# A change to a kernel

A Trainium2 kernel in Tile for eight cores. Each change is traced through the code before it is run; then its result is given, and at the end why.

## The inputs

From the reference program:

~~~python
D_MODEL = 1024
BATCH = 1
SEQ = 256
DEPTH = 2
N_SELF = DEPTH // 2
N_CROSS = DEPTH - N_SELF
N_DENSE = (DEPTH + 1) // 2
N_MOE = DEPTH // 2
CONV_WIDTH = 3
N_HEADS = 16
HEAD_DIM = D_MODEL // N_HEADS
BLOCK_Q = 128
D_FF = 2816
D_FF_EXPERT = 2816
N_EXPERTS = 8
TOP_K = 2
RMS_EPS = 1e-6
kernel_name = "yoco_shortconv_stickbreaking_moe"
_drawn_inputs = setup_float32
def setup_float32(seed: int = 0) -> dict:
    key = jax.random.key(0)
    ks = jax.random.split(key, 16)
    f32 = jnp.float32
    d = D_MODEL
    def nrm(k, shape, fan_in):
        return jax.random.normal(k, shape, f32) * (fan_in ** -0.5)
    def gain(k, shape):
        return 1.0 + 0.02 * jax.random.normal(k, shape, f32)
    return {
        "x": jax.random.normal(ks[0], (BATCH, SEQ, d), f32),
        "g_mix": gain(ks[1], (DEPTH, d)),
        "g_ffn": gain(ks[2], (DEPTH, d)),
        "g_final": gain(ks[3], (d,)),
        "a_w_in": nrm(ks[4], (N_SELF, d, 3 * d), d),
        "a_conv_w": nrm(ks[5], (N_SELF, CONV_WIDTH, d), CONV_WIDTH),
        "a_w_out": nrm(ks[6], (N_SELF, d, d), d),
        "g_kv": gain(ks[7], (d,)),
        "w_kv": nrm(ks[8], (d, 2 * d), d),
        "b_w_q": nrm(ks[9], (N_CROSS, d, d), d),
        "b_w_o": nrm(ks[10], (N_CROSS, d, d), d),
        "ffn_w_gu": nrm(ks[11], (N_DENSE, d, 2 * D_FF), d),
        "ffn_w_down": nrm(ks[12], (N_DENSE, D_FF, d), D_FF),
        "moe_w_router": nrm(ks[13], (N_MOE, d, N_EXPERTS), d),
        "moe_w_gu": nrm(ks[14], (N_MOE, N_EXPERTS, d, 2 * D_FF_EXPERT), d),
        "moe_w_down": nrm(ks[15], (N_MOE, N_EXPERTS, D_FF_EXPERT, d), D_FF_EXPERT),
    }
def setup_float32(seed=0):
    import zlib
    import numpy as np
    out = dict(_drawn_inputs(seed))
    spreads = {}
    factors = {}
    for name, (base, spread) in spreads.items():
        noise = np.random.default_rng([zlib.crc32(name.encode()), seed]).standard_normal(out[name].shape)
        drawn = base * np.exp(spread * noise) if base else spread * noise
        out[name] = __import__('jax').numpy.asarray(drawn.astype(out[name].dtype))
    for name, factor in factors.items():
        out[name] = (out[name] * factor).astype(out[name].dtype)
    return out
def setup_inputs():
    return {k: jnp.asarray(v).astype(jnp.bfloat16) for k, v in setup_float32(0).items()}
~~~

## The kernel

This version passes the check below. Parts that the changes do not touch are left out, as marked.

~~~python
import math
from contextlib import ExitStack
import numpy as np
import concourse.bass as bass
from concourse import mybir
F32 = mybir.dt.float32
BF = mybir.dt.bfloat16
U32 = mybir.dt.uint32
AF = mybir.ActivationFunctionType
ALU = mybir.AluOpType
AX = mybir.AxisListType
CORES = ("core_a", "core_b", "hbm")
G = [list(range(8))]
NEG = -1.0e30
SPC = 16.0
LNEXP = "natural_log_exp_and_others"
def input_shard_spec():
    return {
        "a_w_out": (None, None, CORES),
        "a_conv_w": (None, None, CORES),
        "b_w_q": (None, None, CORES),
        "b_w_o": (None, None, CORES),
        "ffn_w_down": (None, CORES, None),
        "moe_w_router": (None, CORES, None),
        "moe_w_gu": (None, CORES, None, None),
        "moe_w_down": (None, CORES, None, None),
        "g_ffn": (None, CORES),
    }
def kernel(tc, ins, outs):
# ... lines 30 to 47 left out
    ):
        keep = tc.keep_in_program_order
        def table(name):
            tc.keep_in_program_order(nc.scalar.preload_act_table_set(name))
        pid = nc.sync.partition_id()
        bufs = [ap.tile([128, 8, 256], BF, name="recv%d" % i) for i in range(2)]
        strecv = ap.tile([72, 256], F32, name="strecv")
# ... lines 55 to 58 left out
        hops = []
        def half(t, j):
            return t.rearrange("q (i j) -> q j i", j=2)[:, j]
        def psum(name):
            return pp.tile([128, 512], F32, name=name, tag="mm")
        def aux(name):
            return pq.tile([128, 512], F32, name=name, tag="aux", bufs=2)
        stream = []
        def wload(dst, src, ahead=3.3):
# ... lines 68 to 72 left out
            for p, c in reversed(stream):
                if flying + c > ahead:
                    tc.add_manual_dep(d.ins, p.ins.name, sync_dep, reason="pace")
# ... lines 76 to 80 left out
        xt = ap.tile([128, 2, 1024], BF, name="xt", tag="xt")
        nc.sync.dma_start(out=xt[:, 0, :], in_=x[0:128, :])
        nc.scalar.dma_start(out=xt[:, 1, :], in_=x[128:256, :])
        gst = ap.tile([8, 128], BF, name="gst")
        nc.scalar.dma_start(out=gst[:], in_=ins["g_mix"][0].rearrange("(k p) -> k p", p=128))
        gst2 = ap.tile([5, 128], BF, name="gst2")
# ... lines 87 to 89 left out
        onesb = ap.tile([128, 128], BF, name="onesb")
        nc.vector.memset(onesb[:], 1.0)
        ones512 = onesb[:].unsqueeze(1).broadcast_to([128, 4, 128])
        def warm(n):
            d = pq.tile([128, 512], F32, name="warm", tag="warm")
            for _ in range(n):
                tc.keep_in_program_order(
                    nc.tensor.matmul(d[:].rearrange("p (a b) -> p a b", a=4), onesb[:], ones512, start=True, stop=True)
                )
        warm(6)
        win = wp.tile([128, 8, 3, 128], BF, name="win")
# ... lines 101 to 105 left out
        wout = wp.tile([128, 8, 128], BF, name="wout")
        osrc = ins["a_w_out"][0].rearrange("(p k) c -> p k c", p=128)
        wload(wout[:].rearrange("p k c -> p (k c)"), osrc.rearrange("p k c -> p (k c)"))
        wfg = wp.tile([128, 8, 2, 352], BF, name="wfg")
# ... lines 110 to 114 left out
        wfd = wp.tile([128, 3, 1024], BF, name="wfd")
# ... lines 116 to 119 left out
        wkv = wp.tile([128, 8, 2, 128], BF, name="wkv")
        ksrc = ins["w_kv"].rearrange("(p k) (t c) -> p k t c", p=128, t=2)
        wq = wp.tile([128, 8, 128], BF, name="wq")
        qsrc = ins["b_w_q"][0].rearrange("(p k) c -> p k c", p=128)
        wo = wp.tile([128, 8, 128], BF, name="wo")
# ... lines 125 to 131 left out
        mgu = wp.tile([128, 8, 5632], BF, name="mgu")
# ... lines 133 to 140 left out
        mdn = {}
        for g, parts in enumerate(
            ((("md0", 22),), (("md1", 22),), (("win", 12), ("wout", 4), ("wfd", 6)), (("wfd", 6), ("wkv", 8), ("wq", 4), ("wo", 4)))
        ):
            k0 = 0
            for tag, n in parts:
                if (g, tag) == (3, "wfd"):
                    off = 6
                else:
                    off = 0
                    t = wp.tile([128, 12 if tag == "wfd" else n, 256], BF, name="mdn_" + tag, tag=tag)
# ... lines 152 to 163 left out
        def tri(name, dt, fill, keep, base, cm, step, op):
            t = ap.tile([128, 128], dt, name=name)
            nc.gpsimd.memset(t[:], keep)
            nc.gpsimd.affine_select(
                out=t[:], in_=t[:], compare_op=op, fill=fill, base=base, pattern=[[step, 128]], channel_multiplier=cm
            )
            return t
        identb = tri("identb", BF, 0.0, 1.0, 0, 1, -1, ALU.is_equal)
        identf = tri("identf", F32, 0.0, 1.0, 0, 1, -1, ALU.is_equal)
        onesf = ap.tile([128, 128], F32, name="onesf")
        nc.vector.memset(onesf[:], 1.0)
        nones = ap.tile([128, 128], BF, name="nones")
        nc.vector.memset(nones[:], -1.0)
        mean8 = ap.tile([8, 128], F32, name="mean8")
        nc.vector.memset(mean8[:], 1.0 / 1024)
        identz = ap.tile([128, 384], BF, name="identz")
# ... lines 180 to 183 left out
        mask3 = ap.tile([128, 384], BF, name="mask3")
        nc.vector.memset(mask3[:], 0.0)
        utri = tri("utri", BF, 0.0, 1.0, 0, -1, 1, ALU.is_gt)
        iot = ap.tile([128, 256], BF, name="iot")
        nc.gpsimd.iota(iot[:], pattern=[[1, 256]], base=0, channel_multiplier=0, allow_small_or_imprecise_dtypes=True)
        gkq = ap.tile([128, 2, 8], BF, name="gkq")
        wr = ap.tile([128, 8], BF, name="wr")
        gfr = ap.tile([1, 128], BF, name="gfr")
        gfq = ap.tile([32, 1024], BF, name="gfq")
        ecol = ap.tile([128, 1], F32, name="ecol")
        sel = ap.tile([72, 9], F32, name="sel")
# ... lines 195 to 205 left out
        spb = ap.tile([128, 1], F32, name="spb")
        nc.vector.memset(spb[:], math.exp(-SPC))
        eps = ap.tile([128, 1], F32, name="eps")
        nc.vector.memset(eps[:], 1e-6)
        def rstd_of(dst, mean, scale=1.0):
            nc.scalar.activation(dst, mean, AF.Ln, scale=scale, bias=eps[: dst.shape[0], :])
            nc.scalar.activation(dst, dst, AF.Exp, scale=-0.5)
        wl = ap.tile([128, 9], F32, name="wl")
        nc.vector.memset(wl[:], 0.0)
        on9 = ap.tile([128, 9], BF, name="on9")
        nc.vector.memset(on9[:], 0.0)
        nc.vector.memset(on9[:, 8:9], 1.0)
        ssq0 = ap.tile([128, 2], F32, name="ssq0")
        junk = ap.tile([128, 1024], BF, name="junk", tag="ys")
        hT = ap.tile([128, 8, 256], BF, name="hT", tag="b4")
        tps = []
        for j in range(2):
            tp = pp.tile([128, 8, 128], BF, name="tp", tag="mm")
# ... lines 224 to 226 left out
        gps = pq.tile([128, 1024], BF, name="gps", tag="aux", bufs=2)
        nc.tensor.transpose(gps[:, 0:8], gst[:], identb[0:8, 0:8])
        warm(4)
        gv = ap.tile([128, 8], F32, name="gv")
# ... lines 231 to 246 left out
        rs0 = ap.tile([128, 2], F32, name="rs0")
        rstd_of(rs0[:], ssq0[:], 1.0 / 1024)
        dg = ap.tile([128, 2, 128], F32, name="dg", tag="dg")
# ... lines 250 to 252 left out
        for t in range(3):
# ... lines 254 to 257 left out
            if t == 0:
# ... lines 259 to 262 left out
                gps2 = pq.tile([128, 1024], BF, name="gps2", tag="aux", bufs=2)
                nc.tensor.transpose(gps2[:, 0:5], gst2[:], identb[0:5, 0:5])
                gv2 = ap.tile([128, 5], F32, name="gv2")
                nc.scalar.copy(gv2[:], gps2[:, 0:5])
        rbq = ap.tile([128, 256], F32, name="rbq", tag="g1", bufs=2)
        nc.scalar.activation(rbq[:], psb[:, 0:256], AF.Square)
        rb0 = ap.tile([128, 256], F32, name="rb0", tag="rb", bufs=2)
        nc.scalar.copy(rb0[:], psb[:, 0:256])
        t1 = ap.tile([128, 256], F32, name="t1", tag="g1", bufs=2)
        u = ap.tile([128, 258], F32, name="u")
# ... lines 273 to 275 left out
        cv = ap.tile([128, 256], F32, name="cv", tag="u1", bufs=2)
# ... lines 277 to 279 left out
        t3 = ap.tile([128, 256], F32, name="t3", tag="sg", bufs=2)
        nc.vector.tensor_mul(t3[:], pin[2][:, 0:256], rb0[:])
        ym = ap.tile([128, 256], BF, name="ym", tag="mine", bufs=2)
        nc.vector.tensor_mul(ym[:], cv[:], t3[:])
        def send(dst, mine, rows=None, a2a=False, perm=False):
            sem = free_sems.pop(0)
            if perm:
                kw = dict(repeat="R (a b) f -> S (R a) b f", sizes={"b": 8})
            elif a2a:
                kw = dict(rearrange="R p S f -> S p R f")
            elif rows:
                kw = dict(repeat="R p f -> S (R p) f")
            else:
                kw = dict(repeat="R p f -> S p R f")
            cc.remote_dma_broadcast_einops(dst, mine, remote_sem=sem, **kw)
            return sem, dst
        def land(*sent):
            for sem, dst in sent:
                cc.wait_inc(sem, 16, acquire=[dst])
        def recv():
            hops.append(0)
            return bufs[len(hops) % 2]
        def stat_row(name, xT):
            sq = ap.tile([128, 256], BF, name="sq", tag="sq")
            nc.scalar.activation(sq[:], xT, AF.Square)
            p = aux("pst")
            nc.tensor.matmul(p[0:1, 0:256], onesb[:, 0:1], sq[:], start=True, stop=True)
            st = ap.tile([9, 256], F32, name=name, tag="st", bufs=2)[0:1, :]
            nc.scalar.copy(st, p[0:1, 0:256])
            return st
        def bcast_rstd(name, lhsT, st):
            p = aux("pbc")
            nc.tensor.matmul(p[:, 0:256], lhsT, st, start=True, stop=True)
            rb = ap.tile([128, 256], F32, name=name, tag="rb", bufs=2)
            rstd_of(rb[:], p[:, 0:256])
            return rb
# ... lines 316 to 318 left out
        sent = send(yall[:], ym[:], perm=True)
        p = psum("po")
        pid_p = nc.tensor.partition_id()
        for j in range(2):
            nc.tensor.matmul(
# ... lines 324 to 326 left out
                start=(j == 0),
                stop=False,
            )
        warm(12)
        land(sent)
        for k in range(8):
            nc.tensor.matmul(p[:, 0:256], wout[:, k, :], yall[:, k, :], start=False, stop=(k == 7))
        x1g = ap.tile([128, 256], BF, name="x1g", tag="mine", bufs=2)
        nc.vector.tensor_scalar_mul(x1g[:], p[:, 0:256], gv2[:, 3:4])
        h1, s1 = recv(), strecv[0:8, :]
        sent = send(h1[:], x1g[:])
        warm(3)
        st1 = stat_row("st1", p[:, 0:256])
        x1T = ap.tile([128, 256], F32, name="x1T", tag="xT", bufs=2)
        x1i = nc.vector.tensor_copy(x1T[:], p[:, 0:256])
        sent_st = send(s1, st1, 1)
        warm(6)
        land(sent, sent_st)
        with tc.issue_after(x1i.ins):
            e16 = ap.tile([128, 16], F32, name="e16")
            nc.vector.tensor_reduce(e16[:], identf[:].rearrange("p (r m) -> p m r", r=8), AX.X, ALU.add)
            selj = ap.tile([128, 2, 32], BF, name="selj")
            nc.gpsimd.memset(selj[:], 0.0)
            for j in range(2):
                nc.vector.tensor_copy(selj[:, j, :].rearrange("q (p i) -> q i p", i=2)[:, j], e16[:])
            rmask = ap.tile([128, 8], F32, name="rmask")
            nc.vector.tensor_scalar(rmask[:], iot[:, 0:8], ecol[:], None, ALU.is_equal)
        aT = ap.tile([128, 3, 256], BF, name="aT", tag="aT")
        for m in range(3):
            c0, c1 = m * 128, min(352, m * 128 + 128)
            w = c1 - c0
            pg = psum("pg")
            for k in range(8):
                nc.tensor.matmul(pg[:w, 0:256], wfg[:, k, 0, c0:c1], h1[:, k, :], start=(k == 0), stop=(k == 7))
            pu = psum("pu")
            for k in range(8):
                nc.tensor.matmul(pu[:w, 0:256], wfg[:, k, 1, c0:c1], h1[:, k, :], start=(k == 0), stop=(k == 7))
# ... lines 364 to 366 left out
            g1 = ap.tile([128, 256], F32, name="g1", tag="g1", bufs=2)
            sg = ap.tile([128, 256], F32, name="sg", tag="sg", bufs=2)
            u1 = ap.tile([128, 256], F32, name="u1", tag="u1", bufs=2)
# ... lines 370 to 373 left out
        dpart = ap.tile([128, 8, 256], BF, name="dpart", tag="b4")
        for m2 in range(4):
            p = psum("pd")
            for i in range(2):
                m = m2 * 2 + i
                for k in range(3):
                    w = 96 if k == 2 else 128
                    nc.tensor.matmul(
                        p[:, i * 256 : (i + 1) * 256],
# ... lines 383 to 386 left out
                    )
            dst = dpart[:, 2 * m2 : 2 * m2 + 2, :].rearrange("p a b -> p (a b)")
            if m2 % 2 == 0:
                nc.vector.tensor_copy(dst, p[:])
            elif m2 == 3:
                nc.vector.tensor_copy(dst[:, 0:224], p[:, 0:224])
                nc.scalar.copy(dst[:, 224:512], p[:, 224:512])
            else:
                nc.scalar.copy(dst, p[:])
        table(LNEXP)
        dall = recv()
        sent = send(dall[:], dpart[:], a2a=True)
        warm(9)
        gkf = ap.tile([128, 2, 8], F32, name="gkf")
        keep(nc.vector.tensor_scalar_mul(gkf[:, 0], gkq[:, 0], 1.0))
# ... lines 402 to 405 left out
        keep(nc.vector.tensor_scalar_mul(wl[:, 0:8], wr[:], gv2[:, 4:5]))
        p = psum("px2")
        nc.tensor.matmul(p[:, 0:256], identf[:], x1T[:], start=True, stop=False)
        land(sent)
        for k in range(8):
            nc.tensor.matmul(p[:, 0:256], identb[:], dall[:, k, :], start=False, stop=(k == 7))
        x2b = ap.tile([128, 256], BF, name="x2b", tag="mine", bufs=2)
        nc.vector.tensor_copy(x2b[:], p[:, 0:256])
        h2, s2 = recv(), strecv[0:8, :]
        sent = send(h2[:], x2b[:], perm=True)
        warm(3)
        st2 = stat_row("st2", p[:, 0:256])
        x2T = ap.tile([128, 256], F32, name="x2T", tag="xT", bufs=2)
        nc.vector.tensor_copy(x2T[:], p[:, 0:256])
        sent_st = send(s2, st2, 1)
        pgf = aux("pgf")
        nc.tensor.matmul(pgf[:, 0:128], onesb[0:1, :], gfr[:], start=True, stop=True)
        gf1 = ap.tile([128, 128], BF, name="gf1")
        nc.scalar.copy(gf1[:], pgf[:, 0:128])
        warm(4)
        land(sent, sent_st)
        za = [psum("z0"), psum("z1")]
        for z in za:
            nc.tensor.matmul(z[:, 0:384], identb[:], mask3[:], start=True, stop=False)
        pk = psum("pk")
        for k in range(8):
            nc.tensor.matmul(pk[:, 0:256], wkv[:, k, 0, :], h2[:, k, :], start=(k == 0), stop=(k == 7))
        rb2 = bcast_rstd("rb2", mean8[:], s2)
        kT = ap.tile([128, 256], BF, name="kT")
        nc.vector.tensor_mul(kT[:], pk[:, 0:256], rb2[:])
        pqr = psum("pqr")
        for k in range(8):
            nc.tensor.matmul(pqr[:, 0:256], wq[:, k, :], h2[:, k, :], start=(k == 0), stop=(k == 7))
        qT = ap.tile([128, 256], BF, name="qT")
        nc.vector.tensor_mul(qT[:], pqr[:, 0:256], rb2[:])
        for h in range(2):
            sl = slice(h * 64, h * 64 + 64)
            z = za[h]
            nc.tensor.matmul(z[:, 0:256], kT[sl, 0:128], qT[sl, :], start=False, stop=False)
            zl = nc.tensor.matmul(z[:, 256:384], kT[sl, 128:256], qT[sl, 128:256], start=False, stop=True)
        ptk = aux("ptk")
        for j in range(2):
            nc.tensor.matmul(
                ptk[:, j : j + 1], s2[:, j * 128 : (j + 1) * 128], mean8[:, 0:1], start=True, stop=True
            )
        pv = psum("pv")
        with tc.issue_after(zl.ins):
            for j in range(2):
                for k in range(8):
# ... lines 455 to 460 left out
                    )
            warm(3)
        sps = []
        for h in range(2):
            ab = ap.tile([128, 384], F32, name="ab", tag="ab", bufs=2)
            nc.vector.tensor_scalar_min(ab[:], za[h][:, 0:384], SPC)
            sps.append(ab)
        for ab in sps:
            keep(nc.scalar.activation(ab[:], ab[:], AF.Exp))
        for ab in sps:
            keep(nc.scalar.activation(ab[:], ab[:], AF.Ln, scale=math.exp(-SPC), bias=spb[:]))
        rt2 = ap.tile([128, 2], F32, name="rt2")
        rstd_of(rt2[:], ptk[:, 0:2])
        for h in range(2):
            sp = ap.tile([128, 384], BF, name="sp", tag="sp", bufs=2)
            nc.vector.scalar_tensor_tensor(sp[:], za[h][:, 0:384], SPC, sps[h][:], ALU.max, ALU.add)
            sps[h] = sp
        vv = ap.tile([128, 2, 128], BF, name="vv")
        for j in range(2):
            nc.vector.tensor_scalar_mul(vv[:, j, :], pv[:, j * 128 : (j + 1) * 128], rt2[:, j : j + 1])
        po = [aux("poh"), aux("poh")]
        omine = ap.tile([128, 256], BF, name="omine", tag="mine", bufs=2)
        ats = []
        for h in range(2):
            z, sp = za[h], sps[h]
            nc.tensor.matmul(z[:, 0:256], ntri[:], sp[:, 0:256], start=False, stop=True, skip_group_check=True)
            nc.tensor.matmul(z[:, 128:256], nones[:], sp[:, 256:384], start=False, stop=True, skip_group_check=True)
            nc.tensor.matmul(z[:, 256:384], ntri[:], sp[:, 256:384], start=False, stop=True, skip_group_check=True)
            at = ap.tile([128, 384], BF, name="at", tag="at", bufs=2)
            nc.scalar.activation(at[:], z[:, 0:384], AF.Exp)
            ats.append(at)
        for h in range(2):
            sl = slice(h * 64, h * 64 + 64)
            nc.tensor.matmul(po[0][sl, 0:128], vv[:, 0, sl], ats[h][:, 0:128], start=True, stop=True)
            nc.tensor.matmul(po[1][sl, 0:128], vv[:, 0, sl], ats[h][:, 128:256], start=True, stop=False)
            pol = nc.tensor.matmul(po[1][sl, 0:128], vv[:, 1, sl], ats[h][:, 256:384], start=False, stop=True)
        nc.scalar.copy(omine[:, 0:128], po[0][:, 0:128])
        nc.vector.tensor_copy(omine[:, 128:256], po[1][:, 0:128])
        oall = recv()
        sent = send(oall[:], omine[:], perm=True)
        p = psum("pwo")
        nc.tensor.matmul(p[:, 0:256], identf[:], x2T[:], start=True, stop=False)
        pt = [psum("pwt") for _ in range(2)]
        for j in range(2):
            nc.tensor.matmul(pt[j][:, 0:128], half(x2T[:], j), identf[:], start=True, stop=False)
        with tc.issue_after(pol.ins):
            warm(10)
        land(sent)
        for k in range(8):
            nc.tensor.matmul(p[:, 0:256], wo[:, k, :], oall[:, k, :], start=False, stop=(k == 7))
        x3T = ap.tile([128, 256], F32, name="x3T", tag="sg", bufs=2)
        nc.vector.tensor_copy(x3T[:], p[:, 0:256])
        sq3 = ap.tile([128, 256], BF, name="sq3", tag="sq")
        nc.scalar.activation(sq3[:], p[:, 0:256], AF.Square)
        pl = aux("pl")
        for j in range(2):
            for k in range(8):
                keep(nc.tensor.matmul(pt[j][:, 0:128], half(oall[:, k], j), wo[:, k, :], start=False, stop=(k == 7)))
            if j == 0:
                keep(nc.tensor.matmul(pl[0:9, 0:256], wl[:], x3T[:], start=True, stop=False))
        x3g = ap.tile([128, 2, 128], BF, name="x3g", tag="mine", bufs=2)
        x3t = ap.tile([128, 256], F32, name="x3t")
        for j in range(2):
            nc.vector.tensor_mul(x3g[:, j, :], pt[j][:, 0:128], gf1[:])
        nc.tensor.matmul(pl[0:9, 0:256], on9[:], sq3[:], start=False, stop=True)
        st3 = ap.tile([9, 256], F32, name="st3", tag="st", bufs=2)
        st3i = nc.scalar.copy(st3[:], pl[0:9, 0:256])
        for j in range(2):
            with tc.issue_after(st3i.ins):
                nc.scalar.copy(x3t[:, j * 128 : (j + 1) * 128], pt[j][:, 0:128])
        x3m = ap.tile([128, 4, 2, 2, 128], BF, name="x3m", tag="x3m")
        for r in range(8):
            nc.gpsimd.tensor_scalar(
                x3m[:, r // 2, :, r % 2, :],
                x3t[:].rearrange("p (j d) -> p j d", j=2),
# ... lines 536 to 541 left out
        sent = send(h3[:], x3g[:].rearrange("p j d -> p (j d)"))
        warm(7)
        land(sent_st, sent)
        pr = aux("pr")
        for j in range(2):
            nc.tensor.matmul(pr[:, j * 16 : j * 16 + 9], half(s3, j), sel_l, start=True, stop=True)
        warm(4)
        m8 = ap.tile([128, 2, 8], F32, name="m8")
        i8 = ap.tile([128, 2, 8], U32, name="i8")
        for j in range(2):
            nc.vector.max(m8[:, j, :], pr[:, j * 16 : j * 16 + 8])
        for j in range(2):
            nc.vector.max_index(i8[:, j, :], m8[:, j, :], pr[:, j * 16 : j * 16 + 8])
        rt3 = ap.tile([128, 2], F32, name="rt3")
        rstd_of(rt3[:], pr[:, 0:32].rearrange("p (j e) -> p j e", j=2)[:, :, 8])
        eq = ap.tile([128, 2, 2], F32, name="eq")
        nc.vector.tensor_scalar(eq[:], i8[:, :, 0:2], ecol[:], None, ALU.is_equal)
        selb = ap.tile([128, 2], BF, name="selb")
        nc.vector.tensor_add(selb[:], eq[:, :, 0], eq[:, :, 1])
        ppos = aux("ppos")
        nc.tensor.matmul(ppos[:, 2:3], onesb[:], selb[:, 0:1], start=True, stop=False)
        nc.tensor.matmul(ppos[:, 2:3], onesb[:], selb[:, 1:2], start=False, stop=True)
        nc.tensor.matmul(ppos[:, 0:1], utri[:], selb[:, 0:1], start=True, stop=True)
        nc.tensor.matmul(ppos[:, 1:2], utri[:], selb[:, 1:2], start=True, stop=False)
        nc.tensor.matmul(ppos[:, 1:2], onesb[:], selb[:, 0:1], start=False, stop=True)
        warm(4)
        cnti = ap.tile([1, 2], mybir.dt.int32, name="cnti")
        nc.vector.tensor_scalar(cnti[:, 0:1], ppos[0:1, 2:3], 64.0, None, ALU.max)
        n_pe = nc.tensor.value_load(cnti[0:1, 0:1], min_val=64, max_val=256)
        sr = [nc.tensor.shape_register(i) for i in range(3)]
        ms = [nc.tensor.move_shape([sr[0]], [[(1, n_pe)]])]
        n_ac = nc.scalar.value_load(cnti[0:1, 0:1], min_val=64, max_val=256)
        sra = [nc.scalar.shape_register(i) for i in range(3)]
        past = (n_ac - 1) >> 7
        msa = [
            nc.scalar.move_shape([sra[0]], [[(1, n_ac), (256, 2)]]),
            nc.scalar.move_shape([sra[1]], [[(1, past * 127 + 1), (128, 2)]]),
            nc.scalar.move_shape([sra[2]], [[(1, past * 255 + 1)]]),
        ]
        rsel = ap.tile([128, 2], F32, name="rsel")
        nc.vector.tensor_mul(rsel[:], rt3[:], selb[:])
        Pm = ap.tile([128, 2, 256], BF, name="Pm", tag="ab", bufs=2)
        for j in range(2):
            pm = nc.vector.tensor_scalar(
                Pm[:, j, :], iot[:], ppos[:, j : j + 1], rsel[:, j : j + 1], ALU.is_equal, ALU.mult
            )
        with tc.issue_after(pm.ins):
            n_dv = nc.vector.value_load(cnti[0:1, 0:1], min_val=64, max_val=256)
            srd = [nc.vector.shape_register(i) for i in range(2)]
            msd = nc.vector.move_shape(srd, [[(1, n_dv)], [(1, n_dv), (256, 2)]])
        def dcopy(i, out, in_):
            d = nc.vector.tensor_copy(out.shape_from_register(srd[i]), in_.shape_from_register(srd[i]))
            tc.add_manual_dep(d.ins, msd.ins.name, nosync, reason="shape")
            return d
        def dact(out, in_, func, i=0):
            d = nc.scalar.activation(out.shape_from_register(sra[i]), in_.shape_from_register(sra[i]), func)
            tc.add_manual_dep(d.ins, msa[i].ins.name, nosync, reason="shape")
            return d
        def dmm(i, out, lhsT, rhs, **kw):
            d = nc.tensor.matmul(out.shape_from_register(sr[i]), lhsT, rhs.shape_from_register(sr[i]), **kw)
            tc.add_manual_dep(d.ins, ms[i].ins.name, nosync, reason="shape")
            return d
        hs = ap.tile([128, 8, 256], BF, name="hs", tag="xt")
        for r2 in range(4):
            pgt = psum("pgt")
            for r in range(2):
                for j in range(2):
                    dmm(
                        0,
                        pgt[:, r * 256 : (r + 1) * 256],
                        h3[:, r2 * 2 + r, j * 128 : (j + 1) * 128],
                        Pm[:, j, :],
                        start=(j == 0),
                        stop=(j == 1),
                    )
            dst = hs[:, r2 * 2 : r2 * 2 + 2, :].rearrange("p a b -> p (a b)")
            if r2 % 2 == 0:
                hsv = dcopy(1, dst, pgt[:])
            else:
                hsa = dact(dst, pgt[:], AF.Copy)
        with tc.issue_after(hsv.ins), tc.issue_after(hsa.ins):
            pos = ap.tile([128, 2], F32, name="pos")
            nc.vector.tensor_copy(pos[:], ppos[:, 0:2])
            dd = ap.tile([128, 2], F32, name="dd")
            nc.vector.tensor_sub(dd[:], m8[:, :, 1], m8[:, :, 0])
            nc.vector.tensor_mul(dd[:], dd[:], rt3[:])
            ex = ap.tile([128, 2], F32, name="ex")
            nc.scalar.activation(ex[:], dd[:], AF.Exp)
            w1 = ap.tile([128, 2], F32, name="w1")
            nc.vector.tensor_scalar_add(w1[:], ex[:], 1.0)
            nc.vector.reciprocal(w1[:], w1[:])
            w2 = ap.tile([128, 2], F32, name="w2")
            nc.vector.tensor_mul(w2[:], ex[:], w1[:])
            gate = ap.tile([128, 2], F32, name="gate")
# ... lines 636 to 638 left out
            PG = ap.tile([128, 2, 256], BF, name="PG", tag="ab", bufs=2)
# ... lines 640 to 644 left out
        ea = wp.tile([128, 22, 256], BF, name="ea", tag="wfg")
        sgs, ups = [], []
        for i in range(2):
            sgs.append(ap.tile([128, 512], BF, name="sgm", tag="sg", bufs=2))
            ups.append(ap.tile([128, 512], BF, name="upm", tag="g1", bufs=2))
            keep(nc.gpsimd.memset(sgs[i][:], 0.0))
            keep(nc.gpsimd.memset(ups[i][:], 0.0))
        for mm in range(0, 22, 2):
            pg = psum("pg")
            pu = psum("pu")
            for i in range(2):
                m = mm + i
                for p, o in ((pg, 0), (pu, 2816)):
                    for k in range(8):
                        last = dmm(
                            0,
                            p[:, i * 256 : (i + 1) * 256],
                            mgu[:, k, o + m * 128 : o + (m + 1) * 128],
                            hs[:, k, :],
                            start=(k == 0),
                            stop=(k == 7),
                        )
            sg, up = sgs[mm // 2 % 2], ups[mm // 2 % 2]
            dact(sg[:], pg[:], AF.Silu)
            dcopy(1, up[:], pu[:])
            nc.vector.tensor_mul(ea[:, mm : mm + 2, :].rearrange("p a b -> p (a b)"), up[:], sg[:])
        with tc.issue_after(last.ins):
            past_pe = (n_pe - 1) >> 7
            ms.append(nc.tensor.move_shape([sr[1]], [[(1, past_pe * 255 + 1)]]))
            ms.append(nc.tensor.move_shape([sr[2]], [[(1, past_pe * 127 + 1)]]))
        PGT = ap.tile([128, 2, 256], BF, name="PGT")
        table(LNEXP)
        yT = ap.tile([128, 8, 256], BF, name="yT", tag="b4")
        keep(nc.gpsimd.memset(yT[:], 0.0))
        ys = ap.tile([128, 2, 1024], BF, name="ys", tag="ys")
        yp = ap.tile([128, 4, 512], BF, name="yp", tag="xt")
        KT = 18
        py = {}
        def down(g, k0, k1, end=22):
            for k in range(k0, k1):
                for i in range(2):
                    db = g * 2 + i
                    if k == 0:
                        py[db] = psum("py")
                    keep(
                        dmm(
                            0,
                            py[db][:, 0:256],
                            mdn[g, k][:, i * 128 : i * 128 + 128],
                            ea[:, k, :],
                            start=(k == 0),
                            stop=(k == end - 1),
                        )
                    )
                    if k == end - 1:
                        dcopy(0, yT[:, db, :], py[db][:, 0:256])
        def turn(g):
            tp = pq.tile([128, 2, 128], BF, name="tpy", tag="aux", bufs=2)
            tq = pq.tile([128, 2, 128], F32, name="tqy", tag="aux", bufs=2)
            for i in range(2):
                keep(nc.tensor.transpose(tp[:, i, :], yT[:, g * 2 + i, 0:128], identb[:]))
            for i in range(2):
                keep(dmm(2, tq[:, i, :], yT[:, g * 2 + i, 128:256], identb[:], start=True, stop=True))
            gs = slice(g * 256, g * 256 + 256)
            nc.vector.tensor_copy(ys[:, 0, gs], tp[:].rearrange("p a b -> p (a b)"))
            dact(ys[:, 1, gs], tq[:].rearrange("p a b -> p (a b)"), AF.Copy, 1)
        def turn_gates():
            pgT = pq.tile([128, 1024], BF, name="pgT", tag="warm")
            for h in range(2):
                for j in range(2):
                    keep(
                        nc.tensor.transpose(
                            pgT[:, h * 256 + j * 128 : h * 256 + (j + 1) * 128],
                            PG[:, j, h * 128 : (h + 1) * 128],
                            identb[:],
                        )
                    )
            nc.scalar.copy(PGT[:].rearrange("p a b -> p (a b)"), pgT[:, 0:512])
        def open3():
            ps = []
            for j in range(2):
                p = psum("pc")[:, 0:256]
                keep(nc.tensor.matmul(p, identb[:], x3m[:, 3, j].rearrange("p h c -> p (h c)"), start=True, stop=True))
                ps.append(p)
            return ps
        def combine(g, parts=None):
            gs = slice(g * 256, g * 256 + 256)
            if g < 3:
                whole = psum("pc")
                parts = [whole[:, 0:256], whole[:, 256:512]]
            for j in range(2):
                p = parts[j]
                ts = slice(j * 128, j * 128 + 128)
                keep(
                    nc.tensor.matmul(p, PGT[:, 0, ts], ys[:, 0, gs], start=(g < 3), stop=True, skip_group_check=True)
                )
                keep(dmm(1, p, PGT[:, 1, ts], ys[:, 1, gs], start=False, stop=True, skip_group_check=True))
            if g == 3:
                nc.vector.tensor_copy(yp[:, g, 0:256], parts[0])
                nc.scalar.copy(yp[:, g, 256:512], parts[1])
            else:
                nc.vector.tensor_tensor(yp[:, g, :], whole[:], x3m[:, g].rearrange("p j h c -> p (j h c)"), ALU.add)
        tick = ap.tile([1, 1], F32, name="tick")
        yr = recv()[:].rearrange("p a b -> p (a b)")
        sent = []
        def deliver(g0, g1, behind=None):
            dst = yr[:, g0 * 512 : g1 * 512]
            sem = free_sems.pop(0)
            src = yp[:, g0:g1, :].rearrange("p g f -> p (g f)")
            with ExitStack() as after:
                if behind is not None:
                    gate_op = keep(nc.gpsimd.memset(tick[:], 0.0))
                    tc.add_manual_dep(gate_op.ins, behind.ins.name, sync_dep, reason="order")
                    after.enter_context(tc.issue_after(gate_op.ins))
                cc.remote_dma_broadcast_einops(dst, src, remote_sem=sem, rearrange="R (S p) f -> S (R p) f")
            sent.append((sem, dst))
        eat = []
        eg = ap.tile([128, 22 - KT, 256], BF, name="eg")
        def turn_acts():
            tpe = pq.tile([128, 2, 128 * (22 - KT)], BF, name="tpe", tag="warm")
            for h in range(2):
                for k in range(KT, 22):
                    o = (k - KT) * 128
                    keep(nc.tensor.transpose(tpe[:, h, o : o + 128], ea[:, k, h * 128 : (h + 1) * 128], identb[:]))
            for h in range(2):
                t = ap.tile([128, 128 * (22 - KT)], BF, name="eat", tag="ab", bufs=2)
                (nc.scalar.copy if h else nc.vector.tensor_copy)(t[:], tpe[:, h])
                eat.append(t)
        def gather_acts():
            for m in range(0, 22 - KT, 2):
                pe = psum("pe")
                for i in range(2):
                    o = (m + i) * 128
                    p = pe[:, i * 256 : i * 256 + 256]
                    keep(
                        nc.tensor.matmul(
                            p, eat[0][:, o : o + 128], PGT[:, 0, :], start=True, stop=True, skip_group_check=True
                        )
                    )
                    keep(
                        dmm(
                            1, p, eat[1][:, o : o + 128], PGT[:, 1, :], start=False, stop=True, skip_group_check=True
                        )
                    )
                (nc.scalar.copy if m else nc.vector.tensor_copy)(
                    eg[:, m : m + 2, :].rearrange("p a b -> p (a b)"), pe[:]
                )
        def down_tokens(k0, k1, parts):
            for k in range(k0, k1):
                for j in range(2):
                    keep(
                        nc.tensor.matmul(
                            parts[j],
                            eg[:, k - KT, j * 128 : (j + 1) * 128],
                            mdn[3, k],
                            start=False,
                            stop=True,
                            skip_group_check=True,
                        )
                    )
        down(0, 0, 22)
        down(1, 0, 6)
        turn_gates()
        down(1, 6, 8)
        turn(0)
        down(1, 8, 16)
        combine(0)
        down(1, 16, 22)
        down(2, 0, 8)
        turn(1)
        turn_acts()
        down(2, 8, 16)
        combine(1)
        deliver(0, 2, stream[-5][0])
        gather_acts()
        down(2, 16, 22)
        down(3, 0, 8, KT)
        turn(2)
        down(3, 8, 14, KT)
        combine(2)
        deliver(2, 3)
        down(3, 14, KT, KT)
        last_parts = open3()
        down_tokens(KT, 20, last_parts)
        turn(3)
        down_tokens(20, 22, last_parts)
        combine(3, last_parts)
        deliver(3, 4)
        ssq = ap.tile([32, 3], F32, name="ssq")
        junk4 = ap.tile([32, 512], BF, name="junk4", tag="g1", bufs=2)
        xq = ap.tile([32, 1024], F32, name="xq", tag="x3m")
        px = [psum("px4")]
        def gather(g):
            b, o = (px[0], g * 256) if g < 2 else (px[g - 1], 0)
            for j in range(2):
                c = g * 512 + j * 256
                keep(
                    nc.tensor.matmul(
                        b[0:32, o : o + 256], selj[:, j, :], yr[:, c : c + 256], start=(j == 0), stop=(j == 1)
                    )
                )
        def scaled(i, o, n):
            keep(nc.scalar.activation(junk4[:, 0:n], px[i][0:32, 0:n], AF.Square, accum_out=ssq[:, i : i + 1]))
            keep(nc.vector.tensor_mul(xq[:, o : o + n], px[i][0:32, 0:n], gfq[:, o : o + n]))
        land(sent[0])
        gather(0)
        gather(1)
        px += [psum("px4") for _ in range(2)]
        scaled(0, 0, 512)
        land(sent[1])
        gather(2)
        keep(nc.scalar.activation(junk4[:, 0:256], px[1][0:32, 0:256], AF.Square, accum_out=ssq[:, 1:2]))
        base = ap.tile([32, 1], F32, name="base")
        keep(nc.vector.tensor_add(base[:], ssq[:, 0:1], ssq[:, 1:2]))
        keep(nc.vector.tensor_scalar(base[:], base[:], 1.0 / 1024, 1e-6, ALU.mult, ALU.add))
        keep(nc.vector.tensor_mul(xq[:, 512:768], px[1][0:32, 0:256], gfq[:, 512:768]))
        warm(1)
        land(sent[2])
        gather(3)
        scaled(2, 768, 256)
        rf = ap.tile([32, 1], F32, name="rf")
        nc.scalar.activation(rf[:], ssq[:, 2:3], AF.Ln, scale=1.0 / 1024, bias=base[:])
        nc.scalar.activation(rf[:], rf[:], AF.Exp, scale=-0.5)
        ob = ap.tile([32, 1024], BF, name="ob", tag="b4")
        fr = recv()
        sf = []
        for g in range(4):
            gs = slice(g * 256, g * 256 + 256)
            keep(nc.vector.tensor_scalar_mul(ob[:, gs], xq[:, gs], rf[:]))
            sf.append(send(fr[g * 32 : g * 32 + 32], ob[:, gs]))
        for g in range(4):
            land(sf[g])
            (nc.scalar if g % 2 else nc.sync).dma_start(
                out=out[0].rearrange("(r t) (g c) -> g t r c", t=32, c=256)[g], in_=fr[g * 32 : g * 32 + 32]
            )
~~~

## The check

Each version is built for the chip and then run in the instruction-level simulator with its race detector on. The run must end, and the outputs must be finite and agree with the reference within bounds. A version can fail by a data race, a semaphore race, a deadlock, NaN or inf, wrong values, a read of memory that it has not written, or a refusal by the build. The simulator fills memory that was never written with NaN and refuses most reads of bytes that still belong to an earlier tile. Tile gives a tile its slot at its first write; tiles of one tag take their slots in the order in which the code first writes them, while other ready work may be reordered; a deadlock over slots is found when the kernel is built.

## Change 1, to the kernel above

~~~diff
--- before.py
+++ after.py
@@ -568,15 +568,16 @@
         cnti = ap.tile([1, 2], mybir.dt.int32, name="cnti")
         nc.vector.tensor_scalar(cnti[:, 0:1], ppos[0:1, 2:3], 64.0, None, ALU.max)
         n_pe = nc.tensor.value_load(cnti[0:1, 0:1], min_val=64, max_val=256)
-        sr = [nc.tensor.shape_register(i) for i in range(3)]
+        sr = [nc.tensor.shape_register(i) for i in range(4)]
         ms = [nc.tensor.move_shape([sr[0]], [[(1, n_pe)]])]
         n_ac = nc.scalar.value_load(cnti[0:1, 0:1], min_val=64, max_val=256)
-        sra = [nc.scalar.shape_register(i) for i in range(3)]
+        sra = [nc.scalar.shape_register(i) for i in range(4)]
         past = (n_ac - 1) >> 7
         msa = [
             nc.scalar.move_shape([sra[0]], [[(1, n_ac), (256, 2)]]),
             nc.scalar.move_shape([sra[1]], [[(1, past * 127 + 1), (128, 2)]]),
             nc.scalar.move_shape([sra[2]], [[(1, past * 255 + 1)]]),
+            nc.scalar.move_shape([sra[3]], [[(1, past * 127 + 1)]]),
         ]
         rsel = ap.tile([128, 2], F32, name="rsel")
         nc.vector.tensor_mul(rsel[:], rt3[:], selb[:])
@@ -672,13 +673,15 @@
             past_pe = (n_pe - 1) >> 7
             ms.append(nc.tensor.move_shape([sr[1]], [[(1, past_pe * 255 + 1)]]))
             ms.append(nc.tensor.move_shape([sr[2]], [[(1, past_pe * 127 + 1)]]))
+            many = (n_pe + 176) >> 8
+            ms.append(nc.tensor.move_shape([sr[3]], [[(1, 161 - many * 160)]]))
         PGT = ap.tile([128, 2, 256], BF, name="PGT")
         table(LNEXP)
         yT = ap.tile([128, 8, 256], BF, name="yT", tag="b4")
         keep(nc.gpsimd.memset(yT[:], 0.0))
         ys = ap.tile([128, 2, 1024], BF, name="ys", tag="ys")
         yp = ap.tile([128, 4, 512], BF, name="yp", tag="xt")
-        KT = 18
+        KS, KT = 16, 20
         py = {}
         def down(g, k0, k1, end=22):
             for k in range(k0, k1):
@@ -758,50 +761,81 @@
                     after.enter_context(tc.issue_after(gate_op.ins))
                 cc.remote_dma_broadcast_einops(dst, src, remote_sem=sem, rearrange="R (S p) f -> S (R p) f")
             sent.append((sem, dst))
-        eat = []
-        eg = ap.tile([128, 22 - KT, 256], BF, name="eg")
-        def turn_acts():
-            tpe = pq.tile([128, 2, 128 * (22 - KT)], BF, name="tpe", tag="warm")
-            for h in range(2):
-                for k in range(KT, 22):
-                    o = (k - KT) * 128
-                    keep(nc.tensor.transpose(tpe[:, h, o : o + 128], ea[:, k, h * 128 : (h + 1) * 128], identb[:]))
-            for h in range(2):
-                t = ap.tile([128, 128 * (22 - KT)], BF, name="eat", tag="ab", bufs=2)
-                (nc.scalar.copy if h else nc.vector.tensor_copy)(t[:], tpe[:, h])
-                eat.append(t)
-        def gather_acts():
-            for m in range(0, 22 - KT, 2):
-                pe = psum("pe")
+        def down_slots(k0, k1):
+            for k in range(k0, k1):
                 for i in range(2):
-                    o = (m + i) * 128
-                    p = pe[:, i * 256 : i * 256 + 256]
+                    cs = slice(i * 128, i * 128 + 128)
                     keep(
                         nc.tensor.matmul(
-                            p, eat[0][:, o : o + 128], PGT[:, 0, :], start=True, stop=True, skip_group_check=True
+                            rows3[i][:, 0:128],
+                            ea[:, k, 0:128],
+                            mdn[3, k][:, cs],
+                            start=(k == KS),
+                            stop=True,
+                            skip_group_check=True,
                         )
                     )
                     keep(
                         dmm(
-                            1, p, eat[1][:, o : o + 128], PGT[:, 1, :], start=False, stop=True, skip_group_check=True
-                        )
-                    )
-                (nc.scalar.copy if m else nc.vector.tensor_copy)(
-                    eg[:, m : m + 2, :].rearrange("p a b -> p (a b)"), pe[:]
-                )
-        def down_tokens(k0, k1, parts):
-            for k in range(k0, k1):
-                for j in range(2):
-                    keep(
-                        nc.tensor.matmul(
-                            parts[j],
-                            eg[:, k - KT, j * 128 : (j + 1) * 128],
-                            mdn[3, k],
-                            start=False,
+                            2,
+                            rows3[i][:, 128:256],
+                            ea[:, k, 128:256],
+                            mdn[3, k][:, cs],
+                            start=(k == KS),
                             stop=True,
                             skip_group_check=True,
                         )
                     )
+        def turn_last():
+            for i in range(2):
+                for h in range(2):
+                    hs_ = slice(h * 128, h * 128 + 128)
+                    args = rows3[i][:, hs_], yT[:, 6 + i, hs_], identb[:]
+                    kw = dict(start=False, stop=True, skip_group_check=True)
+                    keep(dmm(2, *args, **kw) if h else nc.tensor.matmul(*args, **kw))
+        def rows_out():
+            for h in range(2):
+                for i in range(2):
+                    dst = ys[:, h, 768 + i * 128 : 896 + i * 128]
+                    src = rows3[i][:, h * 128 : h * 128 + 128]
+                    if h:
+                        dact(dst, src, AF.Copy, 3)
+                    else:
+                        (nc.scalar.copy if i else nc.vector.tensor_copy)(dst, src)
+        eat = []
+        eg = ap.tile([128, 2, 256], BF, name="eg")
+        def turn_acts():
+            tpe = pq.tile([128, 2, 128], BF, name="tpe", tag="aux", bufs=2)
+            tqe = pq.tile([128, 2, 128], F32, name="tqe", tag="aux", bufs=2)
+            for k in range(2):
+                keep(nc.tensor.transpose(tpe[:, k, :], ea[:, KT + k, 0:128], identb[:]))
+            for k in range(2):
+                keep(dmm(2, tqe[:, k, :], ea[:, KT + k, 128:256], identb[:], start=True, stop=True))
+            for h in range(2):
+                eat.append(ap.tile([128, 256], BF, name="eat", tag="ab", bufs=2))
+            keep(nc.gpsimd.memset(eat[1][:], 0.0))
+            nc.vector.tensor_copy(eat[0][:], tpe[:].rearrange("p k f -> p (k f)"))
+            dact(eat[1][:], tqe[:].rearrange("p k f -> p (k f)"), AF.Copy, 1)
+        def gather_acts():
+            pe = psum("pe")
+            for i in range(2):
+                p = pe[:, i * 256 : i * 256 + 256]
+                cs = slice(i * 128, i * 128 + 128)
+                kw = dict(stop=True, skip_group_check=True)
+                keep(nc.tensor.matmul(p, eat[0][:, cs], PGT[:, 0, :], start=True, **kw))
+                keep(dmm(1, p, eat[1][:, cs], PGT[:, 1, :], start=False, **kw))
+            nc.scalar.copy(eg[:].rearrange("p a b -> p (a b)"), pe[:])
+        def down_tokens(k, parts):
+            for j in range(2):
+                lhs = eg[:, k - KT, j * 128 : (j + 1) * 128]
+                keep(nc.tensor.matmul(parts[j], lhs, mdn[3, k], start=False, stop=True, skip_group_check=True))
+        def brisk():
+            d = pq.tile([128, 512], F32, name="brisk", tag="warm")
+            keep(dmm(3, d[:, 0:161], onesb[:], Pm[:, 0, 0:161], start=True, stop=True))
+        def down_brisk(g, k0, k1, end=22):
+            for k in range(k0, k1, 2):
+                down(g, k, k + 2, end)
+                brisk()
         down(0, 0, 22)
         down(1, 0, 6)
         turn_gates()
@@ -817,17 +851,20 @@
         combine(1)
         deliver(0, 2, stream[-5][0])
         gather_acts()
-        down(2, 16, 22)
-        down(3, 0, 8, KT)
+        down_brisk(2, 16, 22)
+        down_brisk(3, 0, 8, KS)
         turn(2)
-        down(3, 8, 14, KT)
+        down_brisk(3, 8, 14, KS)
         combine(2)
         deliver(2, 3)
-        down(3, 14, KT, KT)
+        down_brisk(3, 14, KS, KS)
         last_parts = open3()
-        down_tokens(KT, 20, last_parts)
-        turn(3)
-        down_tokens(20, 22, last_parts)
+        rows3 = [aux("rows3") for _ in range(2)]
+        down_slots(KS, KT)
+        turn_last()
+        rows_out()
+        for k in range(KT, 22):
+            down_tokens(k, last_parts)
         combine(3, last_parts)
         deliver(3, 4)
         ssq = ap.tile([32, 3], F32, name="ssq")
~~~

### Trace

1. Hunks in order.
 - Four shape registers instead of three on PE and ACT. `sra[3]` holds `past * 127 + 1`.
 - `ms[3]` loads `sr[3]` with `161 - many * 160`. `KT = 18` becomes `KS, KT = 16, 20`.
 - `eg` shrinks to [128, 2, 256]. `turn_acts` uses two `aux` PSUM tiles, and its `eat` tiles stay on tag `ab`, `bufs=2`. New are `down_slots`, `turn_last`, `rows_out`, `brisk` and `down_brisk`. `brisk` writes a PSUM tile of tag `warm` and reads `Pm`.
 - In the schedule, `down` becomes `down_brisk` after `gather_acts()`, `rows3` takes two `aux` tiles, and `turn(3)` is gone.

2. Shape values. n_pe lies in 64..256. For n=64, (64+176)>>8 = 0 and the length is 161. For n=79, 255>>8 = 0, still 161. For n=80, 256>>8 = 1, giving 1. For n=256, 432>>8 = 1, giving 1. The operands `d[:, 0:161]` and `Pm[:, 0, 0:161]` cover 161 columns, so no access leaves its tile. `dmm` adds the edge from `ms[i]`, and `ms` has index 3 by the third append. `sra[3]` is 1 or 128 and matches the 128-wide `dst` in `rows_out`. Whether a fourth shape register exists is not shown by the Trainium skill; the printed lines give no limit.

3. `turn_acts` arithmetic. `tpe` is 2·128·2 = 512 bytes per partition, `tqe` 2·128·4 = 1024 bytes, each within one 2 KiB bank. `transpose` of bf16 into a bf16 tile has unit step and an even count, which is legal. With past=0, `dmm(2, tqe[:, k, :], ...)` writes column 0 of each k; `dact(..., 1)` reads shape (1 element, stride 128, 2), that is columns 0 and 128. The same columns were written, and the rest of `eat[1]` comes from `keep(nc.gpsimd.memset(eat[1][:], 0.0))`. With past=1 all 256 are written and read. No unwritten read here. The memset is on SBUF, which GpSimd may write.

4. Who holds the `ab` slots? Tag `ab` has two buffers. In code order its tiles are: the two `ab` tiles of the attention, `Pm`, `PG`, then the two `eat` tiles. The `ab` pair was last read by the `scalar_tensor_tensor` that makes `sp`, so `Pm` and `PG` take the two slots. In the old kernel the last printed reader of `Pm` is the `hs` gather, and of `PG` it is `turn_gates`; both precede `turn_acts`, so both slots come free for `eat`.

5. Does the new code change a lifetime there? `brisk` has `keep(dmm(3, d[:, 0:161], onesb[:], Pm[:, 0, 0:161], start=True, stop=True))`. Its calls come from `down_brisk(2, 16, 22)` (k=16, 18, 20: three), `down_brisk(3, 0, 8, KS)` (four), `down_brisk(3, 8, 14, KS)` (three) and `down_brisk(3, 14, KS, KS)` (one): eleven reads of `Pm`, all after `gather_acts()`. A slot is released only after every accessor of its tile, so `Pm` keeps its slot until the eleventh `brisk`.

6. Can the two `eat` tiles still get slots? The first write in code order is the memset of `eat[1]`. It may take the slot of `PG` once `turn_gates` has read it. The next is `nc.vector.tensor_copy(eat[0][:], ...)`. The only other slot is that of `Pm`. If the order of the two were exchanged, one of them would still need the slot of `Pm`, because there are two slots and `Pm`, `eat[0]`, `eat[1]` are three live tiles.

7. Could the `brisk` matmuls run first and free it? `gather_acts` issues `keep(nc.tensor.matmul(p, eat[0][:, cs], PGT[:, 0, :], start=True, **kw))` on TensorE. Every `brisk` matmul is also under `keep` on TensorE, and comes later in the code. The kept order therefore puts the read of `eat[0]` before `brisk`. The cycle is: `brisk` waits behind `gather_acts`; `gather_acts` needs the copy into `eat[0]`; the copy needs the slot of `Pm`; the release of `Pm` needs `brisk`. No schedule opens it: the slot count is fixed and `keep` pins the PE order. The shape length does not matter, since the access exists for 161 columns and for 1. This is found when the kernel is built.

8. Remaining places: `rows3`. `aux` has two slots; `turn(2)` used both, and its readers on VectorE and ScalarE end without waiting on `rows3`. `turn(3)` is no longer called, so nothing competes. `down_slots` reads `ea` and `mdn[3, k]` for k=16..19; `turn_last` adds the transposed `yT[:, 6 + i]`, which holds k=0..15 from `down` with `end=KS`. Coverage with `down_tokens` for k=20, 21 is complete.

9. Do the accumulation groups in `rows3[i]` share a bank? The tile is one bank. At k=16, the matmul on `[:, 0:128]` has `start=(k == KS)` true, then the `dmm` on `[:, 128:256]` is also started. The Trainium skill's PSUM page says a `first_mm` clears the written bits of the whole 2 KiB bank on the quadrants written, without touching data. So the second start clears the bits of columns 0:128. At k=17 the first half runs with start false, finds clear bits and overwrites: the k=16 product of slots 0..127 is lost. At k=18 and 19 it adds. The second half accumulates properly. This happens for i=0 and i=1, and `skip_group_check=True` silences the group check. So columns of group 3 would lack one of 22 k-tiles for the first 128 slots: finite wrong values, if the run got there.

10. `rows_out` with past=0 writes column 0 of each 128-wide piece of `ys[:, 1]`; `combine(3)` then reads one column through `dmm(1, ...)`, which is column 768, written at i=0. With past=1 all 256 columns are written and read. That closes.

11. `brisk`'s PSUM tile sits on tag `warm`, is written and never read, as `warm` does; its release follows its matmul. `turn_gates` used that tag earlier, and its reader `nc.scalar.copy(PGT...)` comes before. No new cycle from there.

12. Weighing. Two faults stand. The lost k=16 product needs a run. The slot cycle over `ab` is certain on every schedule and is met at build, before any value exists. The forecast is a deadlock over slots, with `Pm` kept alive by `brisk` while both `eat` tiles need the two buffers.

Verdict before the run: it deadlocks (chance of passing: 3 in 100).

### Result

The version deadlocked.

~~~text
concourse.bass_interp.DeadlockException: Deadlock detected!
Tile eat_1652 (needed by I-1655, InstTensorCopy from kernel.py::817) is waiting for a slot of tag 'ab' of pool 'a' (bufs=2); all of that tag's slots are held by Pm_981, eat_1653.
If the tiles on a line above must be live at the same time, raise bufs= for their tag or give some of them another tag.
Core 0, ins I-1682, InstMatmult from kernel.py::825 deadlocked waiting for instruction I-1655, InstTensorCopy from kernel.py::817 to complete in instruction I-1682
Core 0, ins I-1683, InstMatmult from kernel.py::602 deadlocked waiting for instruction I-1682, InstMatmult from kernel.py::825 to start in instruction I-1683
Core 0, ins I-1684, InstMatmult from kernel.py::825 deadlocked waiting for instruction I-1655, InstTensorCopy from kernel.py::817 to complete in instruction I-1684
Core 0, ins I-1684, InstMatmult from kernel.py::825 deadlocked waiting for instruction I-1683, InstMatmult from kernel.py::602 to start in instruction I-1684
Core 0, ins I-1685, InstMatmult from kernel.py::602 deadlocked waiting for instruction I-1684, InstMatmult from kernel.py::825 to start in instruction I-1685
Core 0, ins I-1685, InstMatmult from kernel.py::602 deadlocked waiting for instruction I-1683, InstMatmult from kernel.py::602 to start in instruction I-1685
Core 0, ins I-1686, InstTensorCopy from kernel.py::827 deadlocked waiting for instruction I-1683, InstMatmult from kernel.py::602 to complete in instruction I-1686
Core 0, ins I-1686, InstTensorCopy from kernel.py::827 deadlocked waiting for instruction I-1685, InstMatmult from kernel.py::602 to complete in instruction I-1686
Core 0, ins I-1687, InstMatmult from kernel.py::602 deadlocked waiting for instruction I-1685, InstMatmult from kernel.py::602 to start in instruction I-1687
Core 0, ins I-1688, InstMatmult from kernel.py::602 deadlocked waiting for instruction I-1687, InstMatmu
~~~

## Trying a fix

Steps 4 to 7 found it: `eat_1652`, copied at line 817, lacks the `ab` slot that `Pm_981` holds for `brisk`; `eat_1653` has the other. `brisk` needs a live operand outside `ab`, such as `iot`. Step 9's second start in `rows3` is mended too.

~~~diff
--- before.py
+++ after.py
@@ -782,5 +782,5 @@
                             ea[:, k, 128:256],
                             mdn[3, k][:, cs],
-                            start=(k == KS),
+                            start=False,
                             stop=True,
                             skip_group_check=True,
@@ -832,5 +832,5 @@
         def brisk():
             d = pq.tile([128, 512], F32, name="brisk", tag="warm")
-            keep(dmm(3, d[:, 0:161], onesb[:], Pm[:, 0, 0:161], start=True, stop=True))
+            keep(dmm(3, d[:, 0:161], onesb[:], iot[:, 0:161], start=True, stop=True))
         def down_brisk(g, k0, k1, end=22):
             for k in range(k0, k1, 2):
~~~

`Pm` ends at the `hs` gather and `PG` at `turn_gates`, so both `eat` tiles get slots. `iot` is written, finite, 256 wide, and adds no space. One start per `rows3` bank clears all its bits; the second half's first matmul then overwrites and later ones add, keeping k=16. The risk is that this bit-driven opening, or an untried part such as the fourth shape register, is refused in the run. Chance of passing: 82 in 100.

The patched version passed the check.

The pass confirms both hunks together: the `ab` cycle is gone and the sums agree with the reference. It does not prove the `start=False` hunk alone, and the patched version was not run on a chip. The patch cures the fault for the check and adds no order. All eleven `brisk` calls stay; given up is only `Pm` as their operand, and `iot` stays live longer. A tag of their own for the `eat` tiles would also open the cycle, at a cost in SBUF.

## Why change 1 failed

The deciding rule comes from the code and the message: a slot is released only after all accessors of its tile, and the order that `keep` gives on TensorE cannot be changed to bring a late reader forward. Before the change, the last printed reader of `Pm` was the `hs` gather. The activations in `ea`, which `turn_acts` transposes, depend on it, so no reader of `Pm` stood behind a matmul that needed its slot.

On a chip. The build stops while the instructions are being ordered, so no program exists and nothing reaches a chip.

The trace in hindsight. The forecast was right, by the right cause. Steps 5 to 7 decided it, and they hold.

Step 4 speaks of the last printed reader of `PG`; lines that write `PG` are left out, and the message bears out that its slot was free, since `PG` is not among the holders.

Step 9's second fault, the lost k=16 product, was never reached in the failing version, which stopped at the deadlock. The patched version does not have it: the second half's first matmul is issued with `start=False`, finds the bits that the first half's start cleared, and overwrites. No run had the `iot` hunk without this one, so the wrong values themselves were not seen.

To carry over. When a change adds a late read of an existing tile, list the later tiles of its tag and check whether kept order or a data dependency puts that read behind an instruction that needs one of their slots. Where the accumulations of two column ranges of one PSUM bank are interleaved on the same quadrants, check that only the first matmul issued there has start set. A start issued after the other range's last matmul does no harm, since it clears bits and not data.
